# A change to a kernel

A Trainium2 kernel in raw Bass. Each change is traced through the code before it is run; then its result is given, and at the end why.

## The inputs

From the reference program:

~~~python
D_MODEL = 1024
BATCH = 1
SEQ = 512
DEPTH = 2
DEC_BATCH = 8
DEC_SEQ = 8
PAST_LEN = 256
PAGE_SIZE = 128
D_ATTN = D_MODEL // 2
ATTN_HEAD_DIM = 64
N_ATTN_HEADS = D_ATTN // ATTN_HEAD_DIM
ATTN_SCALE = ATTN_HEAD_DIM ** -0.5
D_REC = D_MODEL - D_ATTN
REC_EXPAND = 128
N_REC_HEADS = D_REC // REC_EXPAND
REC_DV = D_REC // N_REC_HEADS
REC_CHUNK = 64
D_FF = 4 * D_MODEL
DILATED_PATTERNS = ((128, 1), (512, 4), (2048, 16))
MAX_WINDOW = max(w for w, _ in DILATED_PATTERNS)
BAND_BLOCK = 128
NUM_BUCKETS = 32
MAX_DISTANCE = MAX_WINDOW
RMS_EPS = 1e-6
NEG_INF = -1e30
MIN_FORGET = 1e-30
IN_COLS = 4 * D_REC + 3 * D_ATTN
kernel_name = "hymba_hgrn2_dilated_swa_decoder_step"
_drawn_inputs = setup_inputs
def setup_inputs(seed: int = 0) -> dict:
    key = jax.random.key(seed)
    ks = jax.random.split(key, 18)
    f32 = jnp.float32
    nrm = lambda k, shape, scale: scale * jax.random.normal(k, shape, f32)
    win = min(MAX_WINDOW, PAST_LEN)
    return {
        "x_prompt": nrm(ks[0], (BATCH, SEQ, D_MODEL), 1.0),
        "x_sample": nrm(ks[1], (DEC_BATCH, DEC_SEQ, D_MODEL), 1.0),
        "state_hgrn": nrm(ks[2], (DEPTH, DEC_BATCH, N_REC_HEADS, REC_EXPAND, REC_DV), 0.5),
        "cache_k": nrm(ks[3], (DEPTH, DEC_BATCH, win, N_ATTN_HEADS, ATTN_HEAD_DIM), 1.0),
        "cache_v": nrm(ks[4], (DEPTH, DEC_BATCH, win, N_ATTN_HEADS, ATTN_HEAD_DIM), 1.0),
        "rel_bias": nrm(ks[5], (NUM_BUCKETS, N_ATTN_HEADS), 0.5),
        "lb_raw": nrm(ks[6], (DEPTH, D_REC), 0.5),
        "w_in": nrm(ks[7], (DEPTH, D_MODEL, IN_COLS), D_MODEL ** -0.5),
        "w_out": nrm(ks[8], (DEPTH, D_MODEL, D_MODEL), D_MODEL ** -0.5),
        "w_up": nrm(ks[9], (DEPTH, D_MODEL, D_FF), D_MODEL ** -0.5),
        "w_down": nrm(ks[10], (DEPTH, D_FF, D_MODEL), D_FF ** -0.5),
        "g_mix_pre": 1.0 + nrm(ks[11], (DEPTH, D_MODEL), 0.02),
        "g_mix_post": 1.0 + nrm(ks[12], (DEPTH, D_MODEL), 0.02),
        "g_mlp_pre": 1.0 + nrm(ks[13], (DEPTH, D_MODEL), 0.02),
        "g_mlp_post": 1.0 + nrm(ks[14], (DEPTH, D_MODEL), 0.02),
        "g_rec_out": 1.0 + nrm(ks[15], (DEPTH, D_REC), 0.02),
        "g_attn_out": 1.0 + nrm(ks[16], (DEPTH, D_ATTN), 0.02),
    }
def setup_inputs(seed=0):
    import zlib
    import numpy as np
    out = dict(_drawn_inputs(seed))
    spreads = {}
    factors = {'g_mix_post': 3.021,
     'g_mlp_pre': 3.179,
     'g_mlp_post': 9.603,
     'g_rec_out': 18.788,
     'g_attn_out': 10.838}
    for name, (base, spread) in spreads.items():
        noise = np.random.default_rng([zlib.crc32(name.encode()), seed]).standard_normal(out[name].shape)
        drawn = base * np.exp(spread * noise) if base else spread * noise
        out[name] = __import__('jax').numpy.asarray(drawn.astype(out[name].dtype))
    for name, factor in factors.items():
        out[name] = (out[name] * factor).astype(out[name].dtype)
    return out
~~~

## The kernel

This version passes the check below. Parts that the changes do not touch are left out, as marked.

~~~python
from collections import namedtuple
from contextlib import ExitStack
import numpy as np
import concourse.bass as bass
from concourse import mybir
F32 = mybir.dt.float32
F32R = mybir.dt.float32r
U8 = mybir.dt.uint8
ALU = mybir.AluOpType
ACT = mybir.ActivationFunctionType
AX = mybir.AxisListType
P = 128
DEPTH, D, FF = 2, 1024, 4096
TP, NB, TB = 512, 8, 8
TS = NB * TB
TT = TP + TS
KC = D // P
HR, HA, DH = 4, 8, 64
HP = HA // 2
PAST = 256
# ... lines 21 to 24 left out
NBUCKET, MAXDIST = 32, 2048
NREL = 640
N_PAR = 4 * KC + HR + HP
NQ = 4
LEVELS, S_LEVELS = 8, 4
BLOCKS = 100
RING = 4
# ... lines 32 to 34 left out
TILES = (((64, P), (192, P), (0, TS)), ((0, P), (P, P)))
# ... lines 36 to 45 left out
        for kind in ORDER[h]:
# ... lines 47 to 61 left out
    for name, kind, q, halves in (("U0A", "U", 0, (0,)), ("D0A", "D", 0, (0,)), ("U1A", "U", 1, (0,))):
        seq.append((name, m_units(kind, q, halves)))
    seq.append(("OB", o_units(1)))
    for name, kind, q, halves in (("D1A", "D", 1, (0,)), ("U2A", "U", 2, (0,)), ("U0B", "U", 0, (1,)),
                                  ("D0B", "D", 0, (1,)), ("U1B", "U", 1, (1,)), ("D1B", "D", 1, (1,)),
                                  ("U2B", "U", 2, (1,)), ("D2", "D", 2, (0, 1)), ("U3A", "U", 3, (0,)), ("D3A", "D", 3, (0,)),
                                  ("U3B", "U", 3, (1,)), ("D3B", "D", 3, (1,))):
# ... lines 69 to 73 left out
        at = {}
# ... lines 75 to 85 left out
def steps_at():
    at = {}
    def put(ph, i, *step):
        at.setdefault((ph, i), []).append(step)
# ... lines 90 to 95 left out
    for lv in range(LEVELS):
        for g in range(2):
            put("IA", 9 + 2 * lv + g, "lev", 0, lv, g)
# ... lines 99 to 110 stand in the diff
        put(*span[26 + u], "pv", 0, u)
        put(*span[25 + u], "pt", 0, u)
        put(*span[24 + u], "sc", 0, u)
# ... lines 114 to 126 stand in the diff
    put("IB", 0, "vc_in", 1)
    for p in range(HP):
        put("IB", 5 + 2 * p, "s_sel", p)
        put("IB", 4 + 2 * p, "s_pv", p)
        put("IB", 3 + 2 * p, "s_pt", p)
        put("IB", 2 + 2 * p, "s_div", p)
# ... lines 133 to 138 stand in the diff
    put("IB", 12, "a_sq", 0)
    put("IB", 13, "a_sum", 0)
    put("IB", 15, "a_spr", 0, 0)
    put("IB", 16, "a_spr", 0, 1)
    for lv in range(LEVELS):
# ... lines 144 to 222 left out
def rel_buckets(dist):
    exact = NBUCKET // 2
    d = np.maximum(dist, exact).astype(np.float32)
    large = exact + (np.log(d / exact) / np.float32(np.log(MAXDIST / exact)) * (NBUCKET - exact)).astype(np.int32)
    return np.where(dist < exact, dist, np.minimum(large, NBUCKET - 1))
def constants():
# ... lines 229 to 235 stand in the diff
    s, r = np.arange(P)[:, None], np.arange(P // 2)[None]
    masks = []
    for lv in range(1, LEVELS):
# ... lines 239 to 241 left out
    masks = np.stack(masks, 1).astype(np.uint8)
    dist = 511 - np.arange(NREL)
    count = sum(((dist >= 0) & (dist % d == 0) & (dist <= w)).astype(int) for w, d in WINDOWS)
    rel = np.zeros((NBUCKET + 1, NREL), np.float32)
    rel[rel_buckets(np.maximum(dist, 0)), np.arange(NREL)] = 8.0 * (count > 0)
    rel[NBUCKET] = np.where(count > 0, 8.0 * np.log(np.maximum(count, 1)), NEG)
    return cst, masks, rel
class Steps:
    def __init__(self, eng, sem):
        self.eng, self.sem, self.n = eng, sem, 0
# ... lines 252 to 256 left out
def build(nc, xT, w, par, lbr, relb, s0, kcT, vc, cst_d, msk_d, rel_d, yT, sp_o, kT_o, v_o, ss_o, rel_row, rel_scr):
    ctx = ExitStack()
    at = [1152]
    def place(name, shape, dt=F32, offset=None):
        size = int(np.prod(shape[1:])) * (1 if dt == U8 else 4)
        if offset is None:
            offset = at[0]
            at[0] += (size + 31) // 32 * 32
        return nc.alloc_sbuf_tensor_at(name, list(shape), dt, offset=offset)
# ... lines 266 to 269 left out
    o_hh, o_hl, o_reg, o_key, o_vt, o_va = [], [], [], [], [], []
    hh, hl, reg, key, vt, va = [], [], [], [], [], []
    for h in range(2):
        n = WIDE[h]
        for tiles, starts, name, shape, dt in ((hh, o_hh, "h_high", [P, KC, n], F32R), (hl, o_hl, "h_rest", [P, KC, n], F32R),
                                               (reg, o_reg, "reg", [P, 24, n], F32), (key, o_key, "key", [P, HP, n], F32),
                                               (vt, o_vt, "v_tok", [P, 3 - h, 512], F32),
# ... lines 277 to 282 stand in the diff
    f4 = [place(f"f_tot4_{h}", [P, HR, WIDE[h] // 4], offset=o_f + 8 * WIDE[h]) for h in range(2)]
# ... lines 284 to 290 stand in the diff
    sqs = place("squares", [P, 2, WIDE[0]])
    ssq = place("square_sum", [P, WIDE[0]])
# ... lines 293 to 296 left out
    masks = place("masks", [P, LEVELS - 1, P // 2], U8)
    ts_cache = place("ts_cache", [P, PAST])
    ts_new = place("ts_new", [P, HP * (TS + 2 * TB)])
# ... lines 300 to 312 left out
    ident = cst[:, 0:P]
    half_ones = cst[:, P:2 * P]
    seq_mask = cst[:, 256:264]
    head_mask = cst[:, 264:272]
    tok_sel = cst[:, 272:288]
    def part(h, first):
        return o_reg[h] + 4 * WIDE[h] * first
    fz = [reg[h][:, 0:4, :] for h in range(2)]
    qq = [reg[h][:, 4:8, :] for h in range(2)]
    qa = [reg[h][:, 8:12, :] for h in range(2)]
# ... lines 323 to 329 stand in the diff
    o_raw, o_sq, ao = fz, qq, qa
# ... lines 331 to 339 stand in the diff
    prob = [place("prob0", [P, 2, 256], offset=o_key[1]), place("prob1", [P, 2, 512], offset=o_hh[1] + 4096)]
    pt = [place("prob_t0", [P, 2, 256], offset=o_key[1] + 2048), place("prob_t1", [P, 2, 512], offset=o_hl[1] + 4096)]
    bias = [[place(f"bias0_{s}", [P, 2, 256], offset=o_va[1] + 2048 * s) for s in range(2)],
# ... lines 343 to 345 left out
    rel_l = place("rel_l", [P, HA], offset=o_vt[1] + 4 * NREL)
    ps = ctx.enter_context(nc.psum_tensor("ps", [P, 8, 512], F32))
# ... lines 348 to 354 stand in the diff
             "ss_done", "ss_max", "sp_exp", "sp_norm", "sp_t", "spt_there", "spv_done", "mo_set", "sel_done", "so_there",
             "a_sq", "a_ms", "a_sum", "a_root", "a_inv", "a_spr", "a_scaled", "a_hi", "a_lo",
             "sq", "ssq", "n_ms", "n_root", "n_inv", "nap", "x_even", "x_odd", "h_hi", "h_even", "h_odd",
             "u_sq", "u_set", "dv", "st_out", "k_out", "v_out", "y_out"]
    S = {n: ctx.enter_context(nc.semaphore(n)) for n in names}
# ... lines 360 to 369 left out
    by = {(o.l, o.ph, o.i): o for o in outs}
    made = {(o.l, o.kind, o.h, o.k, o.tile): o for o in outs}
    def evicted(l, kind, h, k, tile=None):
        o = made[l, kind, h, k, tile]
        return S["ev_" + o.ev], o.evn
# ... lines 375 to 393 left out
    heads = [slice(2 * g, 2 * g + 2) for g in range(2)]
    with nc.Block() as block:
        @block.sync
        def _(sp):
# ... lines 398 to 412 left out
            for v in range(RING, 2 * RING):
                name, value = lo_of[v - RING]
                sp.wait_ge(S[name], value)
# ... lines 416 to 423 left out
            def rel_tab(l, n):
# ... lines 425 to 429 left out
                    .then_inc(S["ts_in"], 16)
                own_keys = ts_new[rows, :].rearrange("p (pair n) -> p pair n", pair=HP)[:, :, TB * b:TB * b + TB]
# ... lines 432 to 451 stand in the diff
                    sp.wait_ge(S["blk"], o.n + 1)
                    if h:
# ... lines 454 to 459 left out
                    else:
                        sp.wait_ge(S["v_out"], 48 * l)
# ... lines 462 to 467 left out
            def kc_in(l, p):
                if p:
                    sp.wait_ge(S["ss_done"], HP * l + p)
                else:
# ... lines 472 to 478 stand in the diff
                else:
                    sp.wait_ge(S["blk"], by[l, "IA", 31].n + 1)
# ... lines 481 to 485 left out
            def k_store(l, h):
                sem, value = evicted(l, "K", h, HP - 1)
                sp.wait_ge(sem, value)
                c = slice(FIRST[h], FIRST[h] + WIDE[h])
                sp.dma_start(kT_o[l:l + 1, :, :, c].rearrange("o p j t -> p (o j) t"), key[h][:]).then_inc(S["k_out"], 16)
            def v_store(l, h):
                sem, value = evicted(l, "V", h, 1, len(TILES[h]) - 1)
                sp.wait_ge(sem, value)
# ... lines 494 to 497 left out
            def state_out(l):
                sp.wait_ge(S["st_done"], 8 * l + 8)
                sp.dma_start(sp_o[l:l + 1].rearrange("o p h v -> p (o h) v"), states[:, :, 0, :]).then_inc(S["st_out"], 16)
# ... lines 501 to 506 left out
            table = {"rel_row": rel_row_, "rel_all": rel_all, "rel_tab": rel_tab, "state_in": state_in, "s_upd": s_upd,
                     "bias_in": bias_in, "kc_in": kc_in, "vc_in": vc_in, "k_store": k_store, "v_store": v_store,
                     "state_out": state_out, "y_store": y_store}
            for o in outs:
                for v in free_at[o.n]:
                    if v + 2 * RING < n_loads:
                        name, value = lo_of[v + RING]
# ... lines 514 to 520 stand in the diff
        def _(pool):
            V = nc.gpsimd
            for n, (tile, value) in enumerate(((ones[:], 1.0), (eps[:], EPS), (rel_l[NBUCKET:NBUCKET + 1, :], 1.0),
# ... lines 524 to 526 left out
                V.memset(tile, value).then_inc(S["one_set"], 1)
# ... lines 528 to 532 left out
            def lev(l, h, lv, g):
                if lv == 0:
                    return
# ... lines 536 to 541 stand in the diff
                s, n, cols, f = level_of(h, lv, g)
# ... lines 543 to 560 stand in the diff
                V.tensor_tensor(hl[h][:, heads[g], :], o_sq[h][:, heads[g], :], hh[h][:, heads[g], :].bitcast(F32),
                                ALU.subtract).then_inc(S["r_lo"], 1)
            def a_spr(l, h, g):
# ... lines 564 to 568 left out
            def post(l, k, h, p):
# ... lines 570 to 574 left out
                V.tensor_tensor(x[:, c, cols], x[:, c, cols], acc[h][:, c, :], ALU.add).then_inc(S["x_odd"], 1)
            def pre(l, k, h, p):
# ... lines 577 to 582 left out
            rest(0)
            for p in range(4):
# ... lines 585 to 591 stand in the diff
        def _(act):
            A = nc.scalar
            def high(v):
                act.wait_ge(S[f"w_in{v % RING}"], 16 * (v // RING + 1))
                A.activation(whi[:, v % RING], raw[:, v % RING], ACT.Copy).then_inc(S["w_hi"], 1)
            def square(m, c, src, n):
# ... lines 598 to 601 left out
                A.activation(sqs[:, c % 2, 0:n], src, ACT.Square).then_inc(S["sq"], 1)
# ... lines 603 to 655 left out
                    if o.l and o.kind == "V" and o.k == 0 and o.tile == 0:
# ... lines 657 to 670 left out
            def after(o):
                n = WIDE[o.h]
                if o.kind == "U":
# ... lines 674 to 679 left out
                    A.activation(uh[o.h][:, o.k, :], tmp[:, s, 0:n], ACT.Square).then_inc(S["u_sq"], 1)
# ... lines 681 to 683 left out
            def k_t(l, h):
                for g in range(2):
                    act.wait_ge(S["k_t"], 4 * l + 2 * h + g + 1)
# ... lines 687 to 702 stand in the diff
            def r_sum(l, h):
                act.wait_ge(S["r_ms"], 2 * l + h + 1)
                if h == 0:
                    A.activation(r_root[0:TS, 8:12], ps[0:TS, 2, 8:12], ACT.Sqrt, bias=eps[0:TS], scale=1.0 / P)
                A.activation(r_root[:, 0:8], ps[:, 2, 0:8], ACT.Sqrt, bias=eps[:], scale=1.0 / P).then_inc(S["r_root"], 1)
            def r_spr(l, h, g):
                k = 4 * l + 2 * h + g
# ... lines 710 to 716 stand in the diff
            def sc_(l, h, u):
                n, k = unit(l, h, u), (2 * h + u % 2 + 1) * P
# ... lines 719 to 755 left out
            def a_sum(l, h):
# ... lines 757 to 759 left out
                A.activation(root[:, 0:16], den2[:, 0:16], ACT.Sqrt, scale=1.0 / DH).then_inc(S["a_root"], 1)
            def a_spr(l, h, g):
                k = 4 * l + 2 * h + g
                act.wait_ge(S["a_scaled"], 2 * k + 2)
                A.activation(hh[h][:, HR + 2 * g:HR + 2 * g + 2, :], a_sq[h][:, heads[g], :], ACT.Copy).then_inc(S["a_hi"], 1)
# ... lines 765 to 770 left out
            for p in range(4):
                pre(0, 0, 0, p)
            high(2)
# ... lines 774 to 781 stand in the diff
                    evict(o)
                if o.kind == "U":
                    after(o)
                for v in free_at[o.n]:
                    if v + RING < n_loads:
                        act.wait_ge(S["blk"], o.n + 1)
# ... lines 788 to 792 left out
        def _(pe):
            held = {}
            def take(*keys):
                for k in keys:
                    if k in held:
                        pe.wait_ge(*held[k])
# ... lines 799 to 847 left out
            def lev(l, h, lv, g):
# ... lines 849 to 860 left out
                def right(ap):
                    return ap if lv == 0 else ap.rearrange("p (n two s) -> p n two s", two=2, s=s)[:, :, 1, :]
                def to(ap):
                    return ap if lv == 0 else ap.rearrange("p (n s) -> p n s", s=s)
                n = P if lv == 0 else P // 2
                for i in range(2):
                    a = 2 * g + i
                    for c in range(2):
                        o0 = (2 * i + c) * n
                        last = pe.matmul(to(ps[:, bank, o0:o0 + n]), kb[h][:, a, pro(h, c)], right(qq[h][:, a, pro(h, c)]),
                                         start=True, stop=True)
                if h == 0 and lv < S_LEVELS:
                    n = n // 2
                    take(5 + g)
# ... lines 875 to 881 stand in the diff
            def k_t(l, h):
                k = 2 * l + h
                for g in range(2):
                    pe.wait_ge(S["k_up"], 14 * k + 12 + g + 1)
                    take(3 + g)
                    for i in range(2):
                        for c in range(2):
                            o0 = (2 * i + c) * P
                            last = pe.transpose(ps[:, 3 + g, o0:o0 + P], kb[h][:, 2 * g + i, pro(h, c)], ident)
                    n = 5 * l + 3 * h + g + 1
                    held[3 + g] = (S["k_there"], n)
# ... lines 893 to 899 stand in the diff
                for g in range(2):
                    pe.wait_ge(S["k_there"], 5 * l + 3 * h + g + 1)
                    take(3 + g)
                    for i in range(2):
                        a = 2 * g + i
                        for c in range(2):
                            o0 = (2 * i + c) * P
                            last = pe.matmul(ps[:, 3 + g, o0:o0 + P], kt[h][:, a, c, :], vt[h][:, c, a * P:a * P + P],
                                             start=True, stop=True)
                    last.then_inc(S["u_done"], 1)
                    held[3 + g] = (S["st_done"], 8 * l + 4 * h + 2 * g + 2)
            def out(l, h):
                k = 2 * l + h
                for g in range(2):
# ... lines 914 to 916 left out
                    for i in range(2):
                        a = 2 * g + i
                        for c in range(2):
                            o0 = (2 * i + c) * P
                            prev = 2 * h + c - 1
                            last = pe.matmul(ps[:, 3 + g, o0:o0 + P], vt[h][:, c, a * P:a * P + P],
                                             sc[h][:, a, c * P:c * P + P], start=True, stop=(prev < 0))
                            if prev >= 0:
                                last = pe.matmul(ps[:, 3 + g, o0:o0 + P], states[:, a, prev % 3, :],
# ... lines 926 to 949 stand in the diff
                take(2)
                for t, (t0, rows) in enumerate(TILES[h]):
                    for a in range(HR):
                        o0 = 4 * t + a
                        last = pe.matmul(ps[0:rows, 2, o0:o0 + 1], o_sq[h][:, a, t0:t0 + rows], ones[:, 0:1],
                                         start=True, stop=True)
                last.then_inc(S["r_ms"], 1)
                held[2] = (S["r_root"], 2 * l + h + 1)
            def r_spr(l, h, g):
# ... lines 959 to 994 left out
            def pv(l, h, u):
                n, i, jj = unit(l, h, u), 2 * h + u % 2, u // 2
                pe.wait_ge(S["pt_there"], n + 1)
                if u == 0:
                    pe.wait_ge(*evicted(l, "V", h, 1, len(TILES[h]) - 1))
                take(2 if h == 0 else 7)
                bank, c0 = (2 if h == 0 else 7), 0
                for j in range(i + 1):
                    for s in range(2):
                        a = 2 * jj + s
                        last = pe.matmul(ps[DH * s:DH * s + DH, bank, c0:c0 + P], va[j // 2][:, j % 2, a * DH:a * DH + DH],
                                         pt[h][:, s, j * P:j * P + P], start=(j == 0), stop=(j == i))
                last.then_inc(S["pv_done"], 1)
                held[bank] = (S["ao_there"], n + 1)
# ... lines 1009 to 1025 stand in the diff
                n = HP * l + p
                pe.wait_ge(S["sp_norm"], n + 1)
                take(6)
                for k2 in range(2):
                    pe.transpose(ps[:, 6, k2 * P:k2 * P + P], ps_s[:, k2 * P:k2 * P + P], ident)
                pe.transpose(ps[0:TS, 6, 256:384], ps_s[:, PAST:PAST + TS], ident).then_inc(S["sp_t"], 1)
# ... lines 1032 to 1053 left out
            def a_sum(l, h):
# ... lines 1055 to 1061 left out
                last.then_inc(S["a_ms"], 1)
                held[2] = (S["a_sum"], 2 * l + h + 1)
            def a_spr(l, h, g):
                pe.wait_ge(S["a_inv"], 2 * l + h + 1)
                for i in range(2):
                    take(5 + i)
                    for t, (t0, rows) in enumerate(TILES[h]):
                        for s in range(2):
                            c = 8 * t + 2 * (2 * g + i) + s
                            last = pe.matmul(ps[DH * s:DH * s + DH, 5 + i, t0:t0 + rows],
                                             inv[0:rows, c:c + 1].broadcast_to([rows, DH]), ident[0:rows, 0:rows],
                                             start=True, stop=True)
                    last.then_inc(S["a_spr"], 1)
# ... lines 1075 to 1082 stand in the diff
                steps(o, table)
        @block.vector
        def _(dve):
# ... lines 1086 to 1126 left out
            def pre(l, k, h, p):
# ... lines 1128 to 1134 left out
                if p < 4:
                    for c in (2 * p, 2 * p + 1):
                        V.scalar_tensor_tensor(acc[h][:, c, :], x[:, c, cols], gain[:, c:c + 1], every[:, 0:n],
                                               ALU.mult, ALU.mult).then_inc(S["nap"], 1)
# ... lines 1139 to 1144 left out
            n_up = [0]
            def evict(o):
                n = WIDE[o.h]
# ... lines 1148 to 1153 stand in the diff
                elif o.kind == "D":
                    dve.wait_ge(S["blk"], o.n + 1)
# ... lines 1156 to 1158 left out
                    else:
                        if o.k == 0:
                            dve.wait_ge(S["ev_d"], made[o.l, "D", o.h, KC - 1, o.tile - 1].evn)
                        V.tensor_tensor(dst, dst, src, ALU.add).then_inc(S["ev_d"], 1)
# ... lines 1163 to 1207 left out
            def rel(l):
# ... lines 1209 to 1211 left out
            def lev(l, h, lv, g):
                k = 2 * l + h
                dve.wait_ge(S["lv"], 16 * k + 2 * lv + g + 1)
# ... lines 1215 to 1227 stand in the diff
                    return
                def right(ap, m):
                    return ap.rearrange("p (c n two s) -> p c n two s", c=m, two=2, s=s)[:, :, :, 1, :]
                V.copy_predicated(out=right(sc[h][:, heads[g], :].rearrange("p a t -> p (a t)"), 4),
                                  mask=masks[:, lv - 1, :].rearrange("p (n s) -> p n s", s=s).unsqueeze(1)
# ... lines 1233 to 1242 stand in the diff
                V.tensor_tensor(q, q, f[:, :, :, 0].unsqueeze(3).broadcast_to([P, 2, n, s]), ALU.mult).then_inc(S["q_up"], 1)
            def upd(l, h):
                for a in range(HR):
                    g, o0 = a // 2, a % 2 * 256
                    dve.wait_ge(S["u_done"], 4 * l + 2 * h + g + 1)
                    dve.wait_ge(S["k_up"], 14 * (2 * l + h) + 12 + g + 1)
                    if l and h == 0 and a == 0:
                        dve.wait_ge(S["st_out"], 16 * l)
                    for c in range(2):
# ... lines 1252 to 1255 left out
                        else:
# ... lines 1257 to 1260 left out
                            ins = V.scalar_tensor_tensor(states[:, a, t % 3, :], states[:, a, (t - 1) % 3, :],
                                                         f_small[h][4][:, a, c:c + 1], src, ALU.mult, ALU.add)
                        if c == 0:
# ... lines 1264 to 1277 stand in the diff
                    V.reciprocal(r_inv[0:TS, 8:12], r_root[0:TS, 8:12])
                V.reciprocal(r_inv[:, 0:8], r_root[:, 0:8]).then_inc(S["r_inv"], 1)
            def r_spr(l, h, g):
                gain = prm[:, l, 4 * KC:4 * KC + HR]
                k = 4 * l + 2 * h + g
                for i in range(2):
                    a = 2 * g + i
                    dve.wait_ge(S["r_spr"], 2 * k + i + 1)
                    V.scalar_tensor_tensor(o_sq[h][:, a, :], o_raw[h][:, a, :], gain[:, a:a + 1], ps[:, 3 + i, 0:WIDE[h]],
                                           ALU.mult, ALU.mult).then_inc(S["r_mul"], 1)
                dve.wait_ge(S["r_mul"], 2 * k + 2)
                if g == 0:
                    dve.wait_ge(*evicted(l, "G", h, HR - 1))
# ... lines 1291 to 1305 left out
            def sc_(l, h, u):
# ... lines 1307 to 1319 left out
                V.tensor_scalar(mx[:, 4 + o:6 + o], mx[:, 8 + o:10 + o], -0.125, None, ALU.mult).then_inc(S["s_max"], 1)
            def s_sc(l, p):
                n = HP * l + p
                if n == 0:
# ... lines 1324 to 1330 stand in the diff
                dve.wait_ge(S["ss_max"], 4 * n + 3)
                V.tensor_scalar(mx[:, 1:2], mx[:, 0:1], -0.125, None, ALU.mult).then_inc(S["ss_max"], 1)
            def s_div(l, p):
# ... lines 1334 to 1337 left out
                V.tensor_scalar(ps_s[:], ps_s[:], mx[:, 3:4], None, ALU.mult).then_inc(S["sp_norm"], 1)
# ... lines 1339 to 1407 left out
    cst, masks, rel = constants()
# ... lines 1409 to 1437 left out
~~~

## The check

Each version is built for the chip and then run in the instruction-level simulator with its race detector on. The run must end, and the outputs must be finite and agree with the reference within bounds. A version can fail by a data race, a semaphore race, a deadlock, NaN or inf, wrong values, a read of memory that it has not written, or a refusal by the build. The simulator fills memory that was never written with NaN and refuses most reads of bytes that still belong to an earlier tile. The race detector takes semaphore waits and drains, with what follows from them, as order. Queue order serves between TensorE's matmuls and transposes, except in the row-tile case below; on another engine it does not order a compute instruction's write after an earlier compute instruction's read, whatever the distance. It also counts as data races, when nothing orders them, two engines on one PSUM bank and 32-partition quadrant, reads included; two matmuls from different row tiles of one tiling mode into one bank and quadrant; and two Pool instructions in which different Q7 cores both read or both write the same 16 partitions, the cores being counted from each operand's start partition. A wait on an engine's compute instruction covers its earlier compute instructions. Most reads of SBUF or PSUM bytes last written under another tensor's name are refused, padding included.

## Change 1, to the kernel above

~~~diff
--- before.py
+++ after.py
@@ -99,12 +99,13 @@
     put("IA", 18, "bias_in", 0, 0)
     put("IA", 18, "bias_in", 0, 1)
     put("IA", 25, "state_in", 0)
-    put("IA", 25, "state_in", 1)
+    put("IA", 25, "state_in", 2)
     put("IA", 20, "q_big", 0)
     put("IA", 20, "k_store", 0)
     put("IA", 26, "k_t", 0)
     put("IA", 26, "q_big", 1)
     put("IA", 27, "kc_in", 0)
+    put("IA", 27, "kc_own", 0)
     put("IA", 28, "v_store", 0)
     span = [("IA", i) for i in range(32)] + [("IB", i) for i in range(IB_CUT)]
     for u in range(8):
@@ -114,13 +115,14 @@
     put("IA", 26, "bias_in", 0, 2)
     put("IA", 28, "bias_in", 0, 3)
     put("IB", 0, "upd", 0)
-    put("IB", 0, "state_in", 2)
+    put("IB", 0, "state_in", 1)
     put("IB", 0, "vc_in", 0)
-    put("IB", 0, "wide", 0)
+    put("IB", 1, "v_t")
+    put("IB", 2, "wide", 0)
     put("IB", 1, "state_in", 3)
     put("IB", 2, "out", 0)
-    for a in range(HR):
-        put("IB", 3 + a, "s_upd", a)
+    for q in range(4):
+        put("IB", 3 + q, "s_upd", q)
     put("IB", 8, "r_sum", 0)
     put("IB", 9, "r_spr", 0, 0)
     put("IB", 10, "r_spr", 0, 1)
@@ -133,6 +135,7 @@
         put("IB", 1 + 2 * p, "s_sc", p)
         if p + 1 < HP:
             put("IB", 1 + 2 * p, "kc_in", p + 1)
+            put("IB", 1 + 2 * p, "kc_own", p + 1)
         if p + 2 < HP:
             put("IB", 4 + 2 * p, "vc_in", p + 2)
             put("IB", 2 + 2 * p, "q_big", p + 2)
@@ -229,7 +232,7 @@
     eye = np.eye(P, dtype=np.float32)
     half = np.kron(np.eye(2), np.ones((DH, DH))).astype(np.float32)
     row = np.arange(P)
-    seq_of_tok = (row // TB)[:, None] == np.arange(NB)[None]
+    seq_of_tok = (row % TS // TB)[:, None] == np.arange(NB)[None]
     head_of_row = ((row % 64) // TB)[:, None] == np.arange(HA)[None]
     tok_of_row = (row // 64 * TB + row % TB)[:, None] == np.arange(2 * TB)[None]
     cst = np.concatenate([eye, half, seq_of_tok, head_of_row, tok_of_row], 1).astype(np.float32)
@@ -277,6 +280,8 @@
                                                (va, o_va, "va_tok", [P, 3 - h, 512], F32)):
             starts.append(at[0])
             tiles.append(place(f"{name}{h}", shape, dt))
+            if tiles is vt and h:
+                at[0] += 4 * HP * TB
     o_f = at[0]
     at[0] += 4096
     f2 = [place(f"f_tot2_{h}", [P, HR, WIDE[h] // 2], offset=o_f) for h in range(2)]
@@ -284,7 +289,7 @@
     f_small = [[place(f"f_tot{8 << i}_{h}", [P, HR, (WIDE[h] if i == 0 else 256) // (8 << i)]) for i in range(5)]
                for h in range(2)]
     states = place("states", [P, HR, 3, P])
-    kts = place("ks_tok", [P, HR * P])
+    kts = place("ks_tok", [P, HR // 2 * P])
     qbig = place("qbig", [P, 2, HP, P])
     ps_s = place("probs_s", [P, PAST + TS])
     pts = place("probs_st", [P, 3 * P])
@@ -323,7 +328,7 @@
     gg = [reg[h][:, 12:16, :] for h in range(2)]
     kb = [reg[h][:, 16:20, :] for h in range(2)]
     sc = [place(f"sc{h}", [P, HR, 256], offset=part(h, 20)) for h in range(2)]
-    scs = place("scs", [P, HR, TS], offset=part(0, 20) + 4096)
+    scs = place("scs", [P, HR // 2, TS], offset=part(0, 20) + 4096)
     acc = [reg[h][:, 0:8, :] for h in range(2)]
     uh = [place(f"u_high{h}", [P, KC, WIDE[h]], F32R, offset=part(h, 8)) for h in range(2)]
     ul = [place(f"u_rest{h}", [P, KC, WIDE[h]], F32R, offset=part(h, 16)) for h in range(2)]
@@ -331,9 +336,9 @@
     kt = [place("k_tok0", [P, HR, 2, P], offset=part(1, 20)), place("k_tok1", [P, HR, 2, P], offset=part(0, 16))]
     a_sq = [place(f"att_sq{h}", [P, HP, WIDE[h]], offset=o_vt[h]) for h in range(2)]
     s_in = [place(f"s_in{a}", [P, NB, P], offset=o)
-            for a, o in enumerate((o_f, part(1, 12), o_hh[0], part(1, 20)))]
+            for a, o in enumerate((o_f, o_hh[0], part(1, 12), part(1, 20)))]
     v_exp = place("v_exp", [P, NB, P], offset=o_hl[0])
-    kc = [place(f"kc{s}", [P, HP, PAST], offset=o) for s, o in enumerate((part(0, 16), o_vt[1]))]
+    kc = [place(f"kc{s}", [P, HP, PAST + TB], offset=o) for s, o in enumerate((part(0, 16), o_vt[1]))]
     vcs = [[place(f"vc{i}{s}", [P, 2, 512], offset=o) for s, o in enumerate(two)]
            for i, two in enumerate(((o_hh[0] + 16 * WIDE[0], o_hl[0] + 16 * WIDE[0]), (o_va[1], part(1, 8))))]
     mo = [place(f"mo{i}", [P, 512], offset=o_key[1] + 2048 * i) for i in range(2)]
@@ -348,7 +353,7 @@
     names = ["x_part0", "x_part1", "x_part2", "x_part3", "x_in1", "c_in", "l_in", "p_in", "one_set", "lb_set", "lb_exp", "rel_mm", "rel_cp", "row_in", "tab_in",
              "ts_in", "w_in0", "w_in1", "w_in2", "w_in3", "w_hi", "w_lo_p", "w_lo_d", "blk", "ev_a", "ev_d",
              "f_set", "gate", "lv", "q_up", "k_up", "k_t", "k_there", "u_done", "st_done", "o_done", "o_there",
-             "v_wide", "su_done", "s_dec", "s_new", "s0_in0", "s0_in1", "s0_in2", "s0_in3", "s_out",
+             "v_wide", "su_done", "s_dec", "s_new", "s0_in0", "s0_in1", "s0_in2", "s0_in3", "s_out0", "s_out1", "v_t", "v_there", "k_own",
              "r_ms", "r_root", "r_inv", "r_spr", "r_mul", "r_scaled", "r_hi", "r_lo",
              "qb", "s_done", "s_max", "p_exp", "p_t", "pt_there", "pv_done", "ao_there",
              "b_in00", "b_in01", "b_in10", "b_in11", "kc_in0", "kc_in1", "vc_in00", "vc_in01", "vc_in10", "vc_in11",
@@ -432,20 +437,23 @@
                 sp.dma_start(own_keys, bass.AP(rel_scr, h * NREL + 511, [[HA * NREL - 1, TB], [0, HP], [1, TB]]))\
                     .then_inc(S["ts_in"], 16)
             def state_in(l, a):
-                sp.wait_ge(S["blk"], by[l, "IA", 25 if a < 2 else 31].n + 1)
+                sp.wait_ge(S["blk"], by[l, "IA", 25 if a in (0, 2) else 31].n + 1)
                 if a == 0:
                     sp.wait_ge(S["k_up"], 28 * l + 14)
                     sp.wait_ge(S["q_up"], 32 * l + 16)
                 if a == 3:
                     sp.wait_ge(S["u_done"], 4 * l + 2)
                 if l:
-                    sp.wait_ge(S["s_out"], 64 * l)
+                    sp.wait_ge(S[f"s_out{a % 2}"], 32 * l)
                 sp.dma_start(s_in[a][:].rearrange("p b v -> p (b v)"),
                              s0[l * HR + a:l * HR + a + 1].rearrange("o p b v -> p (o b v)")).then_inc(S[f"s0_in{a}"], 16)
-            def s_upd(l, a):
-                sp.wait_ge(S["s_new"], HR * l + a + 1)
-                sp.dma_start(ss_o[l * HR + a:l * HR + a + 1].rearrange("o p b v -> p (o b v)"),
-                             s_in[a][:].rearrange("p b v -> p (b v)")).then_inc(S["s_out"], 16)
+            def s_upd(l, q):
+                if q % 2 == 0:
+                    return
+                sp.wait_ge(S["s_new"], 8 * l + 2 * q + 2)
+                for a in (q // 2, q // 2 + 2):
+                    sp.dma_start(ss_o[l * HR + a:l * HR + a + 1].rearrange("o p b v -> p (o b v)"),
+                                 s_in[a][:].rearrange("p b v -> p (b v)")).then_inc(S[f"s_out{q // 2}"], 16)
             def bias_in(l, h, j):
                 if j < 2:
                     o = by[l, "IA", 18] if h == 0 else by[l, "IB", 24]
@@ -472,7 +480,7 @@
                     sp.wait_ge(S["k_t"], 4 * l + 2)
                 for s in range(2):
                     b = l * NB + 2 * p + s
-                    sp.dma_start(kc[s][:], kcT[b:b + 1].rearrange("o p j n -> p (o j) n")).then_inc(S[f"kc_in{s}"], 16)
+                    sp.dma_start(kc[s][:, :, 0:PAST], kcT[b:b + 1].rearrange("o p j n -> p (o j) n")).then_inc(S[f"kc_in{s}"], 16)
             def vc_in(l, p):
                 if p > 1:
                     sp.wait_ge(S["spv_done"], HP * l + p - 1)
@@ -514,7 +522,7 @@
                         sp.wait_ge(S[name], value)
                         load(v + 2 * RING)
                 steps(o, table)
-            for name, value in (("s_out", 64 * DEPTH), ("k_out", 32 * DEPTH), ("v_out", 48 * DEPTH), ("st_out", 16 * DEPTH),
+            for name, value in (("s_out0", 32 * DEPTH), ("s_out1", 32 * DEPTH), ("k_out", 32 * DEPTH), ("v_out", 48 * DEPTH), ("st_out", 16 * DEPTH),
                                 ("y_out", 32)):
                 sp.wait_ge(S[name], value)
         @block.gpsimd
@@ -536,6 +544,8 @@
                 n_done = 14 * (2 * l + h) + 2 * (lv - 1) + g
                 pool.wait_ge(S["lv"], 16 * (2 * l + h) + 2 * lv + g + 1)
                 if lv == 1:
+                    if h and g == 0:
+                        pool.wait_ge(S["s_out0"], 32 * l + 32)
                     pool.wait_ge(S["f_set"], 4 * (2 * l + h) + 2 * g + 2)
                 else:
                     pool.wait_ge(S["k_up"], n_done - 1)
@@ -543,18 +553,26 @@
                 keys = kb[h][:, heads[g], cols].rearrange("p a (n two s) -> p a n two s", two=2, s=s)[:, :, :, 0, :]
                 V.tensor_tensor(keys, keys, f[:, :, :, 1].unsqueeze(3).broadcast_to([P, 2, n, s]), ALU.mult)
                 V.tensor_tensor(tot(h, lv)[:, heads[g], 0:n], f[:, :, :, 0], f[:, :, :, 1], ALU.mult).then_inc(S["k_up"], 1)
-            def wide(l, a):
-                if a == 0:
-                    pool.wait_ge(S["blk"], by[l, "IA", 31].n + 1)
-                    sem, value = evicted(l, "I", 0, 1, 2)
-                    pool.wait_ge(sem, value)
+            def wide(l, i):
+                if i == 0:
+                    pool.wait_ge(S["v_there"], l + 1)
+                    pool.wait_ge(*evicted(l, "I", 0, 1, 2))
                 else:
-                    pool.wait_ge(S["su_done"], HR * l + a)
-                V.tensor_tensor(v_exp[0:TS], vt[0][0:TS, 2, a * P:a * P + P].unsqueeze(1).broadcast_to([TS, NB, P]),
-                                seq_mask[0:TS].unsqueeze(2).broadcast_to([TS, NB, P]), ALU.mult).then_inc(S["v_wide"], 1)
-            def s_upd(l, a):
-                if a + 1 < HR:
-                    wide(l, a + 1)
+                    pool.wait_ge(S["su_done"], 4 * l + 2)
+                V.tensor_tensor(v_exp[:], vt[0][:, 2, i * P:i * P + P].unsqueeze(1).broadcast_to([P, NB, P]),
+                                seq_mask.unsqueeze(2).broadcast_to([P, NB, P]), ALU.mult).then_inc(S["v_wide"], 1)
+            def s_upd(l, q):
+                if q == 1:
+                    wide(l, 1)
+            def kc_own(l, p):
+                if p:
+                    pool.wait_ge(S["ss_done"], HP * l + p)
+                else:
+                    pool.wait_ge(S["k_t"], 4 * l + 2)
+                    pool.wait_ge(*evicted(l, "K", 0, HP - 1))
+                for s in range(2):
+                    c = TB * (2 * p + s)
+                    V.tensor_copy(kc[s][:, :, PAST:PAST + TB], key[0][:, :, c:c + TB]).then_inc(S["k_own"], 1)
             def r_spr(l, h, g):
                 k = 4 * l + 2 * h + g
                 pool.wait_ge(S["r_hi"], k + 1)
@@ -585,7 +603,8 @@
                 pre(0, 0, 0, p)
             for v in range(1, RING):
                 rest(v)
-            table = {"lev": lev, "wide": wide, "s_upd": s_upd, "r_spr": r_spr, "a_spr": a_spr, "post": post, "pre": pre}
+            table = {"lev": lev, "wide": wide, "s_upd": s_upd, "kc_own": kc_own, "r_spr": r_spr, "a_spr": a_spr, "post": post,
+                     "pre": pre}
             for o in outs:
                 steps(o, table)
         @block.scalar
@@ -687,16 +706,19 @@
                     A.activation(kt[h][:, heads[g]], ps[:, 3 + g, :].rearrange("p (a c n) -> p a c n", a=2, c=2), ACT.Copy)\
                         .then_inc(S["k_there"], 1)
                     if g == 1 and h == 0:
-                        A.activation(kts[0:TS, :], ps[0:TS, 2, :], ACT.Copy).then_inc(S["k_there"], 1)
+                        A.activation(kts[:], ps[:, 2, 0:2 * P], ACT.Copy).then_inc(S["k_there"], 1)
+            def v_t(l):
+                act.wait_ge(S["v_t"], l + 1)
+                A.activation(vt[0][TS:P, 2, 0:2 * P], ps[TS:P, 2, 0:2 * P], ACT.Copy).then_inc(S["v_there"], 1)
             def out(l, h):
                 for g in range(2):
                     act.wait_ge(S["o_done"], 4 * l + 2 * h + g + 1)
                     src = ps[:, 3 + g, :].rearrange("p (a t) -> p a t", a=2)
                     A.activation(o_raw[h][:, heads[g], pro(h)], src, ACT.Copy)
                     A.activation(o_sq[h][:, heads[g], pro(h)], src, ACT.Square).then_inc(S["o_there"], 1)
-            def s_upd(l, a):
-                if a == HR - 1:
-                    act.wait_ge(S["su_done"], HR * l + HR)
+            def s_upd(l, q):
+                if q == 3:
+                    act.wait_ge(S["su_done"], 4 * l + 4)
                     src = ps[:, 2, 0:256].rearrange("p (a t) -> p a t", a=HR)
                     A.activation(o_raw[0][:, :, 0:TS], src, ACT.Copy)
                     A.activation(o_sq[0][:, :, 0:TS], src, ACT.Square).then_inc(S["o_there"], 1)
@@ -710,7 +732,7 @@
                 act.wait_ge(S["r_scaled"], k + 1)
                 if g == 0:
                     if h == 0:
-                        act.wait_ge(S["s_out"], 64 * l + 64)
+                        act.wait_ge(S["s_out1"], 32 * l + 32)
                     else:
                         act.wait_ge(S["blk"], by[l, "IB", 27].n + 1)
                 A.activation(hh[h][:, heads[g], :], o_sq[h][:, heads[g], :], ACT.Copy).then_inc(S["r_hi"], 1)
@@ -774,8 +796,8 @@
             high(3)
             act.wait_ge(S["lb_set"], 2)
             A.activation(lb[:], lb[:], ACT.Exp).then_inc(S["lb_exp"], 1)
-            table = {"x_sq": x_sq, "norm_sum": norm_sum, "post": post, "pre": pre, "k_t": k_t, "out": out, "s_upd": s_upd,
-                     "r_sum": r_sum, "r_spr": r_spr, "sc": sc_, "pt": pt_, "pv": pv, "s_sc": s_sc, "s_pt": s_pt,
+            table = {"x_sq": x_sq, "norm_sum": norm_sum, "post": post, "pre": pre, "k_t": k_t, "v_t": v_t, "out": out,
+                     "s_upd": s_upd, "r_sum": r_sum, "r_spr": r_spr, "sc": sc_, "pt": pt_, "pv": pv, "s_sc": s_sc, "s_pt": s_pt,
                      "s_sel": s_sel, "a_sq": a_sq_, "a_sum": a_sum, "a_spr": a_spr}
             for o in outs:
                 if o.kind != "D":
@@ -875,7 +897,7 @@
                     held[5 + g] = (S["q_up"], 16 * k + 2 * lv + g + 1)
                     for i in range(2):
                         a, o0 = 2 * g + i, i * n
-                        last = pe.matmul(to(ps[0:TS, 5 + g, o0:o0 + n]), kb[0][:, a, 0:TS], right(qq[0][:, a, 0:TS]),
+                        last = pe.matmul(to(ps[TS * g:TS * g + TS, 5 + g, o0:o0 + n]), kb[0][:, a, 0:TS], right(qq[0][:, a, 0:TS]),
                                          start=True, stop=True)
                 last.then_inc(S["lv"], 1)
                 held[bank] = (S["q_up"], 16 * k + 2 * lv + g + 1)
@@ -893,7 +915,8 @@
                     if g == 1 and h == 0:
                         take(2)
                         for a in range(HR):
-                            last = pe.transpose(ps[0:TS, 2, a * P:a * P + P], kb[0][:, a, 0:TS], ident)
+                            r, o0 = TS * (a // 2), a % 2 * P
+                            last = pe.matmul(ps[r:r + TS, 2, o0:o0 + P], kb[0][:, a, 0:TS], ident, start=True, stop=True)
                         held[2] = (S["k_there"], 5 * l + 3)
                     last.then_inc(S["k_t"], 1)
             def upd(l, h):
@@ -926,24 +949,39 @@
                                                  qq[h][:, a, pro(h, c)], start=False, stop=True)
                     last.then_inc(S["o_done"], 1)
                     held[3 + g] = (S["o_there"], 5 * l + 3 * h + g + 1)
-            def s_upd(l, a):
-                pe.wait_ge(S[f"s0_in{a}"], 16 * (l + 1))
-                o0 = a * TS
+            def v_t(l):
+                pe.wait_ge(*evicted(l, "I", 0, 1, 2))
                 take(2)
-                held.pop(2, None)
-                pe.matmul(ps[:, 2, o0:o0 + TS], vt[0][0:TS, 2, a * P:a * P + P], scs[0:TS, a, :], start=True, stop=False)
-                for b in range(NB):
-                    pe.matmul(ps[:, 2, o0 + b * TB:o0 + b * TB + TB], s_in[a][:, b, :], qq[0][:, a, b * TB:b * TB + TB],
-                              start=False, stop=(b == NB - 1))
-                pe.wait_ge(S["v_wide"], HR * l + a + 1)
+                pe.matmul(ps[TS:P, 2, 0:2 * P], ident[0:TS, 0:TS], vt[0][0:TS, 2, 2 * P:4 * P], start=True, stop=True)\
+                    .then_inc(S["v_t"], 1)
+                held[2] = (S["v_there"], l + 1)
+            def s_upd(l, q):
+                i, half = q // 2, q % 2
+                pair = (i, i + 2)
+                if half == 0:
+                    for a in pair:
+                        pe.wait_ge(S[f"s0_in{a}"], 16 * (l + 1))
+                    take(2)
+                    held.pop(2, None)
+                for m, a in enumerate(pair):
+                    if half == 0:
+                        r = slice(TS * m, TS * m + TS)
+                        pe.matmul(ps[:, 2, a * TS:a * TS + TS], vt[0][r, 2, i * P:i * P + P], scs[r, i, :],
+                                  start=(m == 0), stop=False, skip_group_check=True)
+                    for b in range(4 * half, 4 * half + 4):
+                        c = b * TB
+                        pe.matmul(ps[:, 2, a * TS + c:a * TS + c + TB], s_in[a][:, b, :], qq[0][:, a, c:c + TB],
+                                  start=False, stop=(b == NB - 1), skip_group_check=True)
+                pe.wait_ge(S["v_wide"], 2 * l + i + 1)
                 pe.wait_ge(S["k_there"], 5 * l + 3)
                 take(3, 4)
-                for half in range(2):
-                    last = pe.matmul(ps[:, 3 + half, :].rearrange("p (b v) -> p b v", b=4), kts[0:TS, a * P:a * P + P],
-                                     v_exp[0:TS, 4 * half:4 * half + 4, :], start=True, stop=True)
-                    held[3 + half] = (S["s_new"], HR * l + a + 1)
+                for m in range(2):
+                    r = slice(TS * m, TS * m + TS)
+                    last = pe.matmul(ps[:, 3 + m, :].rearrange("p (b v) -> p b v", b=4), kts[r, i * P:i * P + P],
+                                     v_exp[r, 4 * half:4 * half + 4, :], start=True, stop=True)
+                    held[3 + m] = (S["s_new"], 8 * l + 2 * q + m + 1)
                 last.then_inc(S["su_done"], 1)
-                if a == HR - 1:
+                if q == 3:
                     held[2] = (S["o_there"], 5 * l + 3)
             def r_sum(l, h):
                 pe.wait_ge(S["o_there"], 5 * l + (3 if h == 0 else 5))
@@ -1009,17 +1047,15 @@
             def s_sc(l, p):
                 n = HP * l + p
                 pe.wait_ge(S["qb"], n + 1)
-                pe.wait_ge(*evicted(l, "K", 0, HP - 1))
                 take(5)
                 q = qbig[:, p % 2]
                 for s in range(2):
                     pe.wait_ge(S[f"kc_in{s}"], 16 * (n + 1))
+                pe.wait_ge(S["k_own"], 2 * n + 2)
                 for j in range(HP):
                     for s in range(2):
-                        pe.matmul(ps[64 * s:64 * s + 64, 5, 0:PAST], q[:, j, 64 * s:64 * s + 64], kc[s][:, j, :],
-                                  start=(j == 0), stop=(j == HP - 1))
-                for j in range(HP):
-                    last = pe.matmul(ps[:, 5, PAST:PAST + TS], q[:, j, :], key[0][:, j, 0:TS], start=(j == 0), stop=(j == HP - 1))
+                        last = pe.matmul(ps[64 * s:64 * s + 64, 5, 0:PAST + TB], q[:, j, 64 * s:64 * s + 64], kc[s][:, j, :],
+                                         start=(j == 0), stop=(j == HP - 1))
                 last.then_inc(S["ss_done"], 1)
                 held[5] = (S["ss_max"], 4 * n + 2)
             def s_pt(l, p):
@@ -1075,8 +1111,8 @@
                     held[5 + i] = (S["a_scaled"], 8 * l + 4 * h + 2 * g + i + 1)
             pe.wait_ge(S["one_set"], 2)
             norm_sum(0, 0, 0)
-            table = {"norm_sum": norm_sum, "rel": rel, "lev": lev, "k_t": k_t, "upd": upd, "out": out, "s_upd": s_upd,
-                     "r_sum": r_sum, "r_spr": r_spr, "sc": sc_, "pt": pt_, "pv": pv, "s_sc": s_sc, "s_pt": s_pt,
+            table = {"norm_sum": norm_sum, "rel": rel, "lev": lev, "k_t": k_t, "v_t": v_t, "upd": upd, "out": out,
+                     "s_upd": s_upd, "r_sum": r_sum, "r_spr": r_spr, "sc": sc_, "pt": pt_, "pv": pv, "s_sc": s_sc, "s_pt": s_pt,
                      "s_pv": s_pv, "s_sel": s_sel, "a_sum": a_sum, "a_spr": a_spr}
             for o in outs:
                 gemm(o)
@@ -1148,6 +1184,8 @@
                 src = ps[:, o.n % GEMM_BANKS, 0:n]
                 if o.kind in ("Q", "G"):
                     n_gate[0] += 1
+                    if o.kind == "G" and o.h and o.k == 0:
+                        dve.wait_ge(S["s_out0"], 32 * o.l + 32)
                     dve.wait_ge(S["gate"], n_gate[0])
                     dst = (qq if o.kind == "Q" else gg)[o.h][:, o.k, :]
                     V.tensor_tensor(dst, src, tmp[:, gate_slot[o.n], 0:n], ALU.mult).then_inc(S["ev_d"], 1)
@@ -1215,13 +1253,16 @@
                 if lv:
                     dve.wait_ge(S["q_up"], 16 * k + 2 * (lv - 1) + g + 1)
                 s, n, cols, f = level_of(h, max(lv, 1), g)
+                own_rows = slice(TS * g, TS * g + TS)
                 if lv == 0:
+                    if h and g == 0:
+                        dve.wait_ge(S["s_out1"], 32 * l + 32)
                     V.tensor_tensor(sc[h][:, heads[g], :].rearrange("p a (c t) -> p (a c) t", c=2),
                                     ps[:, 3 + g, :].rearrange("p (c t) -> p c t", t=P),
                                     ident.unsqueeze(1).broadcast_to([P, 4, P]), ALU.mult)
                     if h == 0:
-                        V.tensor_tensor(scs[0:TS, heads[g], :], ps[0:TS, 5 + g, 0:128].rearrange("p (a t) -> p a t", a=2),
-                                        ident[0:TS, 0:TS].unsqueeze(1).broadcast_to([TS, 2, TS]), ALU.mult)
+                        V.tensor_tensor(scs[own_rows], ps[own_rows, 5 + g, 0:128].rearrange("p (a t) -> p a t", a=2),
+                                        ident[own_rows, own_rows].unsqueeze(1).broadcast_to([TS, 2, TS]), ALU.mult)
                     dve.wait_ge(S["f_set"], 4 * k + 2 * g + 2)
                     V.tensor_tensor(qq[h][:, heads[g], :], qq[h][:, heads[g], :], fz[h][:, heads[g], :], ALU.mult)\
                         .then_inc(S["q_up"], 1)
@@ -1233,10 +1274,10 @@
                                   .broadcast_to([P, 4, 64 // s, s]),
                                   data=ps[:, 3 + g, 0:256].rearrange("p (c n s) -> p c n s", c=4, s=s))
                 if h == 0 and lv < S_LEVELS:
-                    V.copy_predicated(out=right(scs[0:TS, heads[g], :].rearrange("p a t -> p (a t)"), 2),
-                                      mask=masks[0:TS, lv - 1, 0:32].rearrange("p (n s) -> p n s", s=s).unsqueeze(1)
+                    V.copy_predicated(out=right(scs[own_rows].rearrange("p a t -> p (a t)"), 2),
+                                      mask=masks[own_rows, lv - 1, 32 * g:32 * g + 32].rearrange("p (n s) -> p n s", s=s).unsqueeze(1)
                                       .broadcast_to([TS, 2, 32 // s, s]),
-                                      data=ps[0:TS, 5 + g, 0:64].rearrange("p (c n s) -> p c n s", c=2, s=s))
+                                      data=ps[own_rows, 5 + g, 0:64].rearrange("p (c n s) -> p c n s", c=2, s=s))
                 if lv > 1:
                     dve.wait_ge(S["k_up"], 14 * k + 2 * (lv - 2) + g + 1)
                 q = qq[h][:, heads[g], cols].rearrange("p a (n two s) -> p a n two s", two=2, s=s)[:, :, :, 1, :]
@@ -1264,14 +1305,18 @@
                             own(ins)
                         else:
                             ins.then_inc(S["st_done"], 1)
-            def s_upd(l, a):
-                s = s_in[a]
-                dve.wait_ge(S["su_done"], HR * l + a + 1)
-                V.tensor_tensor(s[:], s[:], f_small[0][0][:, a, 0:NB].unsqueeze(2).broadcast_to([P, NB, P]), ALU.mult)\
-                    .then_inc(S["s_dec"], 1)
-                dve.wait_ge(S["s_dec"], HR * l + a + 1)
-                V.tensor_tensor(s[:].rearrange("p b v -> p (b v)"), s[:].rearrange("p b v -> p (b v)"),
-                                ps[:, 3:5, :].rearrange("p a b -> p (a b)"), ALU.add).then_inc(S["s_new"], 1)
+            def s_upd(l, q):
+                i, half = q // 2, q % 2
+                dve.wait_ge(S["su_done"], 4 * l + q + 1)
+                for m, a in enumerate((i, i + 2)):
+                    s = s_in[a][:, 4 * half:4 * half + 4, :]
+                    V.tensor_tensor(s, s, f_small[0][0][:, a, 4 * half:4 * half + 4].unsqueeze(2).broadcast_to([P, 4, P]), ALU.mult)\
+                        .then_inc(S["s_dec"], 1)
+                for m, a in enumerate((i, i + 2)):
+                    n = 8 * l + 2 * q + m + 1
+                    s = s_in[a][:, 4 * half:4 * half + 4, :]
+                    dve.wait_ge(S["s_dec"], n)
+                    V.tensor_tensor(s, s, ps[:, 3 + m, :].rearrange("p (b v) -> p b v", b=4), ALU.add).then_inc(S["s_new"], 1)
             def r_sum(l, h):
                 dve.wait_ge(S["r_root"], 2 * l + h + 1)
                 if h == 0:
@@ -1324,7 +1369,9 @@
                     dve.wait_ge(S["ts_in"], 16 * 4 * HA)
                 dve.wait_ge(S["ss_done"], n + 1)
                 V.tensor_tensor(ps_s[:, 0:PAST], ps[:, 5, 0:PAST], ts_cache[:], ALU.add).then_inc(S["ss_max"], 1)
-                V.tensor_tensor(ps_s[:, PAST:PAST + TS], ps[:, 5, PAST:PAST + TS], ts_new[:, p * TS:p * TS + TS], ALU.add)\
+                V.tensor_tensor(ps_s[:, PAST:PAST + TS].rearrange("p (b t) -> p b t", b=NB),
+                                ps[:, 5, PAST:PAST + TB].unsqueeze(1).broadcast_to([P, NB, TB]),
+                                ts_new[:, p * TS:p * TS + TS].rearrange("p (b t) -> p b t", b=NB), ALU.add)\
                     .then_inc(S["ss_max"], 1)
                 dve.wait_ge(S["ss_max"], 4 * n + 2)
                 V.reduce_max(mx[:, 0:1], ps_s[:], AX.X).then_inc(S["ss_max"], 1)
~~~

### Trace

1. Hunks in order.
- Schedule: `state_in` order becomes 0,2 at IA 25, 1 at IB 0 and 3 at IB 1. New steps are `kc_own` and `v_t`, `wide` moves to IB 2, and `s_upd` takes q=0..3.
- `seq_of_tok` repeats for rows 64-127.
- 128 B are added after `v_tok1`; `kts` and `scs` are halved; `s_in[1]` and `s_in[2]` swap places; `kc` rows grow to 264.
- `s_out` splits into `s_out0` and `s_out1`. `v_t`, `v_there` and `k_own` are new.
- SP: `state_in`, `s_upd`, `kc_in` and the final waits.
- Pool: a wait in `lev`, then `wide`, `s_upd` and `kc_own`.
- ACT: `kts` copy, `v_t`, `s_upd`, and `r_spr` on `s_out1`.
- PE: level scores in rows 64g, `k_t`, `v_t`, paired `s_upd`, and `s_sc` with 264 columns.
- DVE: a G1 wait, `lev`, `s_upd`, and a broadcast in `s_sc`.

2. Space. `kc` holds 4*264*4 = 4224 B. At `o_vt[1]` the room is 4096+128 = 4224, so it fits exactly. At `part(0,16)` kb[0] holds 4*320*4 = 5120. `kts` shrinks by 1024 B, so the total falls. `s_in[1]` at `o_hh[0]` takes 4096 B, below vc's start at 16*320 = 5120. `s_in[2]` covers gg[1] exactly.

3. Head mapping. PE `k_t` puts head a at rows `TS * (a // 2)`, columns `a % 2 * P`; ACT copies `ps[:, 2, 0:2 * P]`. `s_upd` reads `kts[r, i * P:...]` with a = i+2m: heads 0,2 for i=0 and 1,3 for i=1. That agrees. `scs[own_rows]` stores head 2g+i at rows 64g, index i, and is read as `scs[r, i, :]`, also the same. `v_t` moves columns 256:512 (heads 2,3) to rows 64:128, columns 0:256, so i picks 0 or 1 and 2 or 3. `seq_mask` row 64+r equals row r.

4. Masks for g=1: rows 64-127 with `32 * g:32 * g + 32`, which are right-half tokens of 64-127. Levels 1 to 3 have blocks of at most 8 tokens, so this diagonal block equals the first. The identity slice `ident[own_rows, own_rows]` is also diagonal. The DVE operands all start at partition 64, in one quadrant.

5. Does `start=(m == 0)` in bank 2 destroy sums? At q=0 head 0 clears the bank's bits, and head 2 comes with start=False on clear bits and overwrites. q=1 adds b=4..7. At q=2 head 1's start clears bits while heads 0 and 2 are complete; the PSUM page of the Trainium skill says bits go, not data. Head 3 then finds clear bits. The sums survive.

6. Row tiles. The two K=64 matmuls, rows 0-63 and 64-127, both write bank 2 across all quadrants. Are they unordered? Between them stand four K=128 matmuls of another tiling mode into the same bank, and queue order serves across those. q=2's first comes after `take(3, 4)` in q=1, a wait on `s_new` that follows `su_done`. The outer products use bank 3 for row tile 0 and bank 4 for row tile 64, never mixed. This is the closest call, and it rests on the interleaving.

7. State counts. `s_dec` and `s_new` rise by 2 per q: n = 8l+2q+m+1 gives 1,2 at q=0 and 7,8 at q=3, and 9 starts layer 1. `held[3 + m]` names the same numbers. SP waits 8l+4 at q=1 and 8l+8 at q=3. DVE decays only b 4*half..+4, after `su_done` 4l+q+1, when PE has read those blocks; q=1 reads the others. `v_wide` counts 2l+i+1, and wide(1) waits for `su_done` 4l+2, both uses of the first `v_exp`.

8. Removed waits. `wide` lost `blk` for IA 31, which guarded hl[0]. It now waits `v_there`; PE issues `v_t` at IB 1 after every IA product, and a wait on an engine's compute instruction covers its earlier compute instructions, so the guard remains. PE `s_sc` lost the K eviction wait; Pool takes it in `kc_own(l,0)` and PE waits `k_own`.

9. `s_out` consumers. Heads 0,2 go to `s_out0` and heads 1,3 to `s_out1`, 32 per layer; `state_in` uses a % 2. Every wait is on the full total issued so far, so no partial completion can satisfy it. Places reused: `o_f` (head 0) by Pool's level 1 of half 1, which waits `s_out0`; gg[1] (head 2) by the G eviction, `s_out0`; `o_hh[0]` (head 1) by ACT `r_spr`, `s_out1`; `part(1,20)` (head 3) by sc[1], `s_out1`. All four are covered. Could the G wait deadlock if G1 came before IB 4? ORDER is left out. Previously gg[1] held head 1, stored at IB 4, so an early G1 is unlikely but not shown.

10. `kc_own`. Each p adds 2, and PE waits 2n+2: 2, 4, 6, 8, then 10. p>0 waits `ss_done` 4l+p, the last reader of kc. For p=0, kb[0]'s last reads are in `k_t`, waited at 4l+2. The kc[1] place in layer 1: does Pool order after old readers? The last reads of `att_sq1` there raise `a_lo`, PE waits for `a_lo` in layer 0's OB products, and its `k_t`, for which Pool waits, follows at IA 26. The chain reaches Pool, though parts of the code are left out. The DMA columns 0:256 and Pool columns 256:264 are disjoint.

11. Order for deadlock. PE IB 1: pv 7, `v_t`, `s_sc(0)`. Pool at IB 1 waits `ss_done` 4l+1 from that; at IB 2 waits `v_there` (ACT IB 1); PE IB 3 needs `v_wide` 2l+1 and then `k_own` from Pool IB 1. Pool IB 4 waits `su_done` 4l+2, raised at PE IB 4, whose needs (DVE q=0 at IB 3) come earlier. No cycle shows.

12. Score values. Own keys of sequence 2p+s fill 8 columns for rows 64s..; the broadcast repeats them over 8 sequences. `ts_new` has a pair pitch of 80, and 80p+8b read from 64p lands at 8(2p+b), the own sequence. Other columns have their mask entry from lines not printed, used before as well; a finite score plus it stays masked. 264 columns fit the bank, and the s halves are in separate quadrants.

13. `v_t` write. Bytes 4096-5120 of `vt[0]` in rows 64-127 overlap `att_sq0` of the previous layer, whose readers precede this layer's products. PE reads them only after `take(2)` on `v_there`.

14. Weighing. No fault was followed to an end. The riskiest access is the pair of K=64 matmuls into bank 2, closed by the K=128 matmuls `s_in[a][:, b, :]` between them; the unseen position of G1 and the kc[1] chain come next. The forecast is a pass.

Verdict before the run: it passes the check (chance of passing: 77 in 100).

### Result

The version failed with a data race.

~~~text
PsumBankConflict: PSUM bank conflict (core 0): PE WRITE(ps) and the earlier PE WRITE(ps) both use PSUM bank 2, partitions 0-31, and nothing orders them: the earlier instruction is PE instruction #1054 and engine PE is only synchronized with PE instructions through #985. PSUM collision: two Tensor Engine matmuls from different row tiles (stationary operands at SBUF partitions 0 and 64, tiling mode 64x128) write the same PSUM bank quadrant (partitions 0-127 and 0-127) without ordering. The PE array runs different row tiles of one tiling mode concurrently; on trn2 this is NRT error 1004 (PSUM_COLLISION) at 4 or more fp32 columns per matmul and silently wrong sums at 1-2 columns.
Prior Instruction I-6174 :  PE Matmult wait:S[v_there]>=1 out=[dt.float32@ps_set+1024:[[4096, 128], [1, 64]]] in=[dt.float32@scs_107_set:[[128, 64], [1, 64]], dt.float32@v_tok0_57_set+1024:[[1536, 64], [1, 128]]] start_tensor_calc=True stop_tensor_calc=False tile_size=(64, 128) tile_position=(0, 0) 
Current Instruction I-6179 :  PE Matmult out=[dt.float32@ps_set+1152:[[4096, 128], [1, 64]]] in=[dt.float32@scs_107_set+8192:[[128, 64], [1, 64]], dt.float32@v_tok0_57_set+99328:[[1536, 64], [1, 128]]] start_tensor_calc=False stop_tensor_calc=False tile_size=(64, 128) tile_position=(64, 0) 
~~~

## Trying a fix

The message names two writes of bank 2 in PE `s_upd`, q=0: head 0's product (`scs` rows 0-63, offset +1024, tile position (0, 0)) and head 2's (`scs` row 64, `ps` +1152, position (64, 0)). Both output all 128 partitions in mode 64x128. The change's `r = slice(TS * m, TS * m + TS)` made them different row tiles. Step 6 let the four K=128 matmuls between them serve as order; queue order gives none here. PE is synchronized only through #985, before #1054. At q=2 heads 1 and 3 repeat the slip; head 2 to head 1 is already ordered by q=1's `take(3, 4)`. The outer products keep one row tile per bank. A repair can make the second product wait for the first; a completion count on these products does so and keeps the row split.

~~~diff
--- before.py
+++ after.py
@@ -354,5 +354,5 @@
              "ts_in", "w_in0", "w_in1", "w_in2", "w_in3", "w_hi", "w_lo_p", "w_lo_d", "blk", "ev_a", "ev_d",
              "f_set", "gate", "lv", "q_up", "k_up", "k_t", "k_there", "u_done", "st_done", "o_done", "o_there",
-             "v_wide", "su_done", "s_dec", "s_new", "s0_in0", "s0_in1", "s0_in2", "s0_in3", "s_out0", "s_out1", "v_t", "v_there", "k_own",
+             "v_wide", "su_done", "su_own", "s_dec", "s_new", "s0_in0", "s0_in1", "s0_in2", "s0_in3", "s_out0", "s_out1", "v_t", "v_there", "k_own",
              "r_ms", "r_root", "r_inv", "r_spr", "r_mul", "r_scaled", "r_hi", "r_lo",
              "qb", "s_done", "s_max", "p_exp", "p_t", "pt_there", "pv_done", "ao_there",
@@ -967,6 +967,8 @@
                     if half == 0:
                         r = slice(TS * m, TS * m + TS)
+                        if m:
+                            pe.wait_ge(S["su_own"], 4 * l + 2 * i + 1)
                         pe.matmul(ps[:, 2, a * TS:a * TS + TS], vt[0][r, 2, i * P:i * P + P], scs[r, i, :],
-                                  start=(m == 0), stop=False, skip_group_check=True)
+                                  start=(m == 0), stop=False, skip_group_check=True).then_inc(S["su_own"], 1)
                     for b in range(4 * half, 4 * half + 4):
                         c = b * TB
~~~

Each pair adds two to `su_own`, so the waits are for 1 and 3 in layer 0 and for 5 and 7 in layer 1, always on a product already issued. No cycle or count race arises, and no bank or SBUF byte moves. The one new semaphore is unlikely to exceed the supply. The remaining risk is a second fault that the early stop hid, chiefly G1's place against `s_out0` or the storage reused by `kc_own`. A pass is more likely than not. Chance of passing: 77 in 100.

The patched version passed the check.

The run confirms that the completion wait removes the reported pair and that no second fault lay behind it: the run ends, so the feared place of G1 and the storage that `kc_own` reuses did no harm. It was not run on a chip. The wait for 3, on heads 1 and 3, was not tested alone. The patch cures the fault and keeps the row split, giving up only PE's freedom to run head 2's product before head 0's has completed, and the same for heads 3 and 1. No other printed place needs mending.

## Why change 1 failed

The deciding rule comes from the check and the message: queue order does not serve between matmuls of different row tiles of one tiling mode that write one PSUM bank and quadrant, and the four full-array matmuls queued between this pair did not change that. The PSUM page of the Trainium skill agrees that software must keep such pairs apart. The `s_upd` before the change took the operands of its K=64 matmuls from `0:TS`, so all used one row tile.

On a chip the hazard between row tiles is measured, but no run here tests whether the four full-array matmuls in between keep the two apart, so harm is unclear.

The trace in hindsight. Step 6 went wrong. It named the exact pair and then closed it: "Between them stand four K=128 matmuls of another tiling mode into the same bank, and queue order serves across those." It assumed that order passes through matmuls of a different tiling mode. The stated rule makes queue order serve "except in the row-tile case below", and no line between the two waits on a semaphore. The closing `take(3, 4)` comes after both m, so it orders q=0 before q=2 but never m=0 before m=1.

The rest of step 6 stands: `take(3, 4)` in q=1 does wait for `s_new`, and the outer products keep tile 0 in bank 3 and tile 64 in bank 4. Step 14 repeated the false closure while calling it the riskiest access. The recounts of `s_dec`, `s_new`, `v_wide` and `k_own` in steps 7 and 10 agree with the code, and the patched version, which leaves those counts alone, passed.

To carry over. When a change puts matmuls of one tiling mode on different row tiles, as the K=64 ones here on partitions 0-63 and 64-127, with outputs in one PSUM bank and quadrant, look for a semaphore wait or a drain, or an order that follows from them, between the two row tiles; full-array matmuls queued between them did not count as order for this check.
